# Transformer layer with attention, pooling features and a gated feed-forward block

A Trainium2 kernel in Tile, and a series of changes to it. Each change is traced through the code, then its result is given.

The kernel runs one layer on 544 token columns, 512 of a prompt and 32 of eight samples with four tokens each. In the projections and the feed-forward products each fp32 operand is split into an F32R high part (scalar engine) and a low part (vector engine), and each product is three matmuls that accumulate in PSUM. The generators `prompt_steps`, `sample_steps` and `u_out` are advanced between projection steps, so attention and pooling work lies between the projection matmuls. The gate and up products go through `Winograd`: `load` fetches blocks of a pair of weight tiles and forms two of the sums with accumulating DMAs, `high` and `prep` form the other sums and split the operands a few units ahead, and seven block products per pair accumulate in the PSUM tiles `X`, `Y` and `Z`. Waits derived from the accesses to each tile, together with a fixed number of slots per tag, order the engines and the DMAs.

## The inputs

The reference program's inputs, by name, type and shape:

~~~text
x_prompt: float32 [1, 512, 2048]
x_sample: float32 [8, 4, 2048]
cache_k: float32 [1, 8, 2048, 16, 64]
cache_v: float32 [1, 8, 2048, 16, 64]
state_pool: float32 [1, 8, 15, 1024]
rel_bias: float32 [32, 16]
norm_mix: float32 [1, 2048]
w_in: float32 [1, 2048, 4096]
w_pool: float32 [1, 4, 256, 256]
pool_scale: float32 [1, 1024]
w_out: float32 [1, 2048, 2048]
norm_ffn: float32 [1, 2048]
w_gate: float32 [1, 2048, 5632]
w_up: float32 [1, 2048, 5632]
w_down: float32 [1, 5632, 2048]
norm_final: float32 [2048]
~~~

## The kernel

This version passes the check below. Parts that the changes do not touch are left out, as marked.

~~~python
import math
from collections import deque
from contextlib import ExitStack
import numpy as np
import concourse.bass as bass
import concourse.tile as tile
from concourse import mybir
F32 = mybir.dt.float32
F32R = mybir.dt.float32r
AF = mybir.ActivationFunctionType
ALU = mybir.AluOpType
AX = mybir.AxisListType
PSUM = bass.MemoryType.PSUM
DRAM = bass.MemoryType.DRAM
P = 128
DM = 2048
KT = DM // P
SEQ = 512
DB, DT = 8, 4
NS = DB * DT
TOK = SEQ + NS
HALF = TOK // 2
H, DH = 16, 64
FF = 5632
NFF = FF // P
NB = 32
WC = 2048
EPS = 1e-6
NEG = -1.0e30
CONFIGS = ((128, 1), (512, 4), (2048, 16))
POOL_W = (2, 4, 8, 16)
PST = 15
KEYS = [i for i in range(WC - 512) if i % 16 < DT] + list(range(WC - 512, WC))
NK = len(KEYS)
NJ = NK // P
NL = NK + NS
HL = NL // 2
NK1 = HL - NS
PIECE = 2048
U_ORDER = [6, 7, 4, 5, 2, 3, 0, 1]
CHUNK = 12
F_ORDER = list(range(12)) + list(range(22, 34)) + list(range(12, 21)) + list(range(34, 37)) + [21] + list(range(37, 44))
def bucket(d):
    if d < NB // 2:
        return max(d, 0)
    v = np.log(np.float32(d) / np.float32(NB // 2)) / np.float32(math.log(WC / (NB // 2))) * np.float32(NB // 2)
    return min(NB // 2 + int(v), NB - 1)
def mult(d):
    return sum(1 for w, s in CONFIGS if 0 <= d <= w and d % s == 0)
def split12(x):
    m, e = np.frexp(np.float64(x))
    hi = np.ldexp(np.round(m * 4096) / 4096, e)
    return np.float32(hi), np.float32(np.float64(x) - hi)
# ... lines 54 to 96 left out
class Stream:
    def __init__(self, nc, pool, units, width, ahead_dma, ahead_prep, held):
        self.nc, self.pool, self.units, self.width = nc, pool, units, width
        self.ahead_dma, self.ahead_prep, self.held = ahead_dma, ahead_prep, held
        self.nd = self.nh = self.np = self.nu = 0
        self.lead = 1
        self.raw, self.parts = {}, {}
    def load(self, upto):
        while self.nd < min(len(self.units), upto):
            ap = self.units[self.nd]
            t = self.pool.tile([P, self.width, P], F32, tag="raw", name="raw", bufs=self.ahead_dma)
            self.nc.sync.dma_start(t[:, :ap.shape[1]], ap)
            self.raw[self.nd] = (t, ap.shape[1])
            self.nd += 1
    def prep(self, upto):
        nc = self.nc
        bufs = self.ahead_prep + self.held + 1
        upto = min(len(self.units), upto)
        while self.np < upto:
            while self.nh < min(len(self.units), self.np + 1 + self.lead):
                self.load(self.nh + 1)
                t, n = self.raw.pop(self.nh)
                hi = self.pool.tile([P, self.width, P], F32R, tag="whi", name="whi", bufs=bufs)
                nc.scalar.activation(hi[:, :n], t[:, :n], AF.Copy)
                self.parts[self.nh] = (t, hi, n)
                self.nh += 1
            t, hi, n = self.parts[self.np]
            lo = self.pool.tile([P, self.width, P], F32R, tag="wlo", name="wlo", bufs=bufs - 1)
            nc.vector.tensor_sub(lo[:, :n], t[:, :n], hi[:, :n].bitcast(F32))
            self.parts[self.np] = (hi, lo, n)
            self.np += 1
    def next(self):
        self.prep(self.nu + 1 + self.ahead_prep)
        self.load(self.np + self.ahead_dma)
        return self.take()
    def take(self):
        r = self.parts.pop(self.nu)
        self.nu += 1
        return r
def program(ctx, tc, a):
    nc = tc.nc
    ctx.enter_context(tc.manual_schedule())
    def pool(name, side="left", **k):
        return tc.tile_pool(name=name, bufs=1, side=side, **k)
    cst = ctx.enter_context(pool("cst"))
    dr = ctx.enter_context(tc.tile_pool(name="dr", bufs=1, space=DRAM))
    pacc = ctx.enter_context(tc.tile_pool(name="pacc", bufs=1, space=PSUM))
    dma = nc.sync.dma_start
    gains = cst.tile([P, 3, KT], F32, name="gains")
    nc.scalar.dma_start(gains, a["gains"])
    ident = cst.tile([P, P], F32, name="ident")
    nc.scalar.dma_start(ident, a["ident"])
    ones = cst.tile([P, 1], F32, name="ones")
    nc.gpsimd.memset(ones, 1.0 / DM)
    fd = dr.tile([H, 640], F32, name="fd")
    mixd = [dr.tile([P, TOK], F32, name=f"mixd{i}") for i in range(KT)]
    x1d = [dr.tile([P, TOK], F32, name=f"x1d{i}") for i in range(KT)]
    def two(t):
        return t.rearrange("p (a b) -> p a b", a=2)
    def acc_tile():
        return pacc.tile([P, 2, 512], F32, tag="acc", name="acc", bufs=2)
    def mm3(acc, wh, wl, xh, xl, i, kt, start, stop):
        for h in range(2):
            c = slice(h * HALF, (h + 1) * HALF)
            o = acc[:, h, :HALF]
            nc.tensor.matmul(o, wh[:, i, :], xh[:, kt, c], start=start, stop=False)
            nc.tensor.matmul(o, wh[:, i, :], xl[:, kt, c], start=False, stop=False)
            nc.tensor.matmul(o, wl[:, i, :], xh[:, kt, c], start=False, stop=stop)
    eps = cst.tile([P, 1], F32, name="eps")
    nc.gpsimd.memset(eps, EPS)
    first = cst.tile([P, 1], F32, name="first")
    nc.scalar.activation(first, eps, AF.Copy)
    def inv_rms_steps(pool, ssum, banks, out=None):
# ... lines 170 to 176 left out
        v, s, r = (pool.tile([P, len(cols)], F32, name=x, tag=x) for x in ("rv", "rs", "rr"))
# ... lines 178 to 194 left out
    def inv_rms(*args):
        for _ in inv_rms_steps(*args):
            pass
    UW = 4
    NU = KT // UW
# ... lines 200 to 218 left out
    hH = hp_.tile([P, KT, TOK], F32R, name="hH")
    hL = hp_.tile([P, KT, TOK], F32R, name="hL")
    rinv = hp_.tile([P, TOK], F32, name="rinv")
    ep = pa.enter_context(pool("ep"))
    psx = ExitStack()
    pS = psx.enter_context(tc.tile_pool(name="pS", bufs=1, space=PSUM))
    qT, kT, vT, spl = {}, {}, {}, {}
    def q_out(hp, acc):
        qT[hp] = ep.tile([P, TOK], F32, name="qT", tag="tA")
        nc.vector.scalar_tensor_tensor(two(qT[hp]), acc[:, :, :HALF], DH ** -0.5, two(rinv), op0=ALU.mult, op1=ALU.mult)
    def k_out(hp, acc):
        kT[hp] = ep.tile([P, TOK], F32, name="kT", tag="tB")
        nc.vector.tensor_mul(two(kT[hp]), acc[:, :, :HALF], two(rinv))
        dma(a["k"][hp], kT[hp])
    def project(acc):
        for u in range(NU):
            wh, wl, _ = ws.next()
            for i in range(UW):
                kt = UW * u + i
                mm3(acc, wh, wl, hH, hL, i, kt, kt == 0, kt == KT - 1)
                yield
    accq, acck = acc_tile(), acc_tile()
    with pool("st", side="right") as sp:
        rb33 = sp.tile([NB + 1, H], F32, name="rb33")
        nc.gpsimd.memset(rb33, 1.0)
        nc.scalar.dma_start(rb33[:NB], a["rel_bias"])
        c33 = sp.tile([NB + 1, 640], F32, name="c33")
        nc.scalar.dma_start(c33, a["c33"])
        f_sb = ep.tile([H, 640], F32, name="f_sb", tag="pm")
        ssum = sp.tile([P, TOK], F32, name="ssum")
        xts = [None] * KT
        def load_x(lo, hi):
            for kt in range(lo, hi):
                xts[kt] = sp.tile([P, TOK], F32, name="xt", tag="xt", bufs=KT)
                dma(xts[kt], a["xT"][kt])
        def norm_step(kt):
            x = xts[kt]
            gcol = gains[:, 0, kt:kt + 1]
            nc.scalar.activation(hH[:, kt, :], x, AF.Copy, scale=gcol)
            nc.vector.scalar_tensor_tensor(hL[:, kt, :], x, gcol, hH[:, kt, :].bitcast(F32), op0=ALU.mult,
                                           op1=ALU.subtract)
        def square_step(kt):
            if kt == 0:
                nc.scalar.activation(ssum, xts[kt], AF.Square)
            else:
                sq = sp.tile([P, TOK], F32, name="sq", tag="sq", bufs=2)
                nc.scalar.activation(sq, xts[kt], AF.Square)
                nc.vector.tensor_add(ssum, ssum, sq)
# ... lines 267 to 277 left out
        for u in range(NU):
            wq, wk = ws.take(), ws.take()
            for i in range(UW):
# ... lines 281 to 292 left out
                if kt == 8:
                    fps = pS.tile([P, 512], F32, tag="S", name="fps")
# ... lines 295 to 302 left out
        accv = pS.tile([P, 2, 512], F32, tag="samp", name="accv")
        racc = [pS.tile([P, 512], F32, tag=t, name="racc") for t in "ST"]
# ... lines 305 to 323 left out
    NBUF = 3
    loaded = deque()
    state = {"n": 0}
    rb4 = at.tile([P, H], F32, name="rb4")
    delta = at.tile([P, DT], F32, name="delta")
    bohR = at.tile([P, NL], F32R, name="bohR")
    browR = at.tile([16, NL], F32R, name="browR")
    selR = at.tile([16, P], F32R, name="selR")
    vmask = at.tile([P, 4, P], F32, name="vmask")
    sel64 = at.tile([P, 64], F32, name="sel64")
    btH = at.tile([P, 4, P], F32R, name="btH")
    btL = at.tile([P, 4, P], F32R, name="btL")
    qz = [at.tile([P, 2, 160], F32, name=f"qz{i}") for i in range(4)]
    qd = [at.tile([P, 2, 32], F32, name=f"qd{i}") for i in range(4)]
    kn = [at.tile([P, NS], F32, name=f"kn{i}") for i in range(4)]
    vn = [at.tile([P, P], F32, name=f"vn{i}") for i in range(4)]
    pt7 = at.tile([P, P], F32, name="pt7")
    rbH = at.tile([P, H], F32R, name="rbH")
    rbL = at.tile([P, H], F32R, name="rbL")
    kvp = [ra.enter_context(pool("kvp", side="right"))]
    def load_piece():
        n = state["n"]
        if n < len(pieces) and len(loaded) < NBUF:
            src = pieces[n]
            t = kvp[0].tile([P, PIECE], F32, tag="kv", name="kv", bufs=NBUF)
            w = src.shape[1] * src.shape[2]
            v = t[:, :w].rearrange("p (c k) -> p c k", c=src.shape[1])
            dma(v, src)
            loaded.append(v)
            state["n"] = n + 1
    for t in qz + qd + vn + [pt7]:
        nc.gpsimd.memset(t, 0.0)
    def setup_steps():
# ... lines 357 to 359 left out
        stage = kvp[0].tile([P, PIECE], F32, tag="kv", name="kv", bufs=NBUF)
# ... lines 361 to 386 left out
    def v_out(hp, acc):
        vT[hp] = at.tile([P, TOK], F32, name="vT", tag="vT", bufs=2)
        nc.vector.tensor_mul(two(vT[hp]), acc[:, :, :HALF], two(rinv))
        dma(a["v"][hp], vT[hp])
    ths = {}
    def bias_load(hp):
        ths[hp] = []
        for s in range(2):
            t = at.tile([P, SEQ], F32, name="th", tag=f"th{s}")
            dma(t, bass.AP(tensor=fd.tensor, offset=fd.offset + (2 * hp + s) * 640, ap=[[1, P], [1, SEQ]]))
            ths[hp].append(t)
    bias_load(0)
    def spread(hp):
        q, k = qT.pop(hp), kT.pop(hp)
        p = hp % 4
        for hl in range(2):
            r = slice(64 * hl, 64 * hl + 64)
            qs = q[r, SEQ:].rearrange("p (h b t) -> p h b t", h=2, b=4)
            z = qz[p][r].rearrange("p h (b c) -> p h b c", b=4)[:, :, :, 4 * hl:4 * hl + 4]
            nc.vector.tensor_copy(z, qs)
            d = qd[p][r].rearrange("p h (b c) -> p h b c", b=4)[:, :, :, 4 * hl:4 * hl + 4]
            nc.vector.tensor_copy(d, qs)
        nc.vector.tensor_copy(kn[p], k[:, SEQ:])
        spl[hp] = q, k
    def prompt_steps(hp):
        v = vT.pop(hp)
        qk = spl.pop(hp)
        qh, kh, ql, kl = (at.tile([P, SEQ], F32R, name=n, tag=n) for n in ("qh", "kh", "ql", "kl"))
# ... lines 415 to 423 left out
        pt = pS.tile([P, 4, P], F32, tag="S", name="tps")
        for j in range(4):
            nc.tensor.transpose(pt[:, j], v[:, j * P:(j + 1) * P], ident)
        vtok = at.tile([P, 4, P], F32, name="vtok", tag="vtok")
        nc.vector.tensor_copy(vtok, pt)
        yield
        pt = pS.tile([P, 4, P], F32, tag="T", name="tps")
# ... lines 431 to 433 left out
        ptt = [at.tile([P, 3, SEQ], F32, name="ptt", tag=f"ptt{s}") for s in range(2)]
        probs, sms = {}, {}
        def scores(i):
            w = (i + 1) * P
            c = slice(i * P, (i + 1) * P)
            ps = [pS.tile([P, 512], F32, tag=t, name="S") for t in "ST"]
# ... lines 440 to 443 left out
            for s in range(2):
                prob = at.tile([P, SEQ], F32, name="prob", tag="prob", bufs=4)
                sm = at.tile([P, 4], F32, name="sm", tag="sm", bufs=4)
# ... lines 447 to 451 left out
        def scaled(n):
            w = (n // 2 + 1) * P
            sm = sms.pop(n)
            nc.vector.reciprocal(sm[:, 3:4], sm[:, 2:3])
            nc.vector.tensor_scalar(probs[n][:, :w], probs[n][:, :w], sm[:, 3:4], None, op0=ALU.mult)
        def turned(n):
            i, s = divmod(n, 2)
            prob = probs.pop(n)
            pt = pS.tile([P, 4, P], F32, tag="ST"[s], name="tps")
            for j in range(i + 1):
                nc.tensor.transpose(pt[:, j], prob[:, j * P:(j + 1) * P], ident)
            m = min(i + 1, 3)
            nc.vector.tensor_copy(ptt[s][:, :m, i * P:(i + 1) * P], pt[:, :m])
            if i == 3:
                nc.scalar.activation(ptt[s][:, 1, :P], pt[:, 3], AF.Copy)
        for i in range(5):
            if i < 4:
# ... lines 469 to 481 left out
        po = pS.tile([P, 512], F32, tag="S", name="O")
        for j in range(4):
            for s in range(2):
                rhs = ptt[s][:, j, j * P:] if j < 3 else ptt[s][:, 1, :P]
                nc.tensor.matmul(po[64 * s:64 * s + 64, j * P:], vtok[:, j, 64 * s:64 * s + 64], rhs,
                                 start=(j == 0), stop=(j == 3), skip_group_check=True)
            if j % 2:
                yield
        m = at.tile([P, SEQ], F32, name="mp", tag="mp")
        nc.vector.tensor_copy(tiles4(m), tiles4(po)[:, :, ::-1])
        dma(mixd[hp][:, :SEQ], m)
        yield
    def sample_steps(g):
        ps = pS.tile([P, 2, 512], F32, tag="samp", name="SS")
        par = [(2 * g + hpl) % 4 for hpl in range(2)]
        for kh in range(2):
            o = ps[:, kh, :HL]
            ks = slice(kh * HL, (kh + 1) * HL)
            nc.tensor.matmul(o, btH[:, g], bohR[:, ks], start=True, stop=False, skip_group_check=True)
            if kh:
                for c in range(4):
                    nc.tensor.matmul(ps[32 * c:32 * c + 32, 1, NK1:HL], qd[par[c // 2]][:, c % 2],
                                     kn[par[c // 2]], start=False, stop=False, skip_group_check=True)
            for bl in range(4):
                kv = loaded.popleft()
                for c in range(4):
                    nc.tensor.matmul(ps[32 * c:32 * c + 32, kh, :kv.shape[2]],
                                     qz[par[c // 2]][:, c % 2, 32 * bl:32 * bl + 32], kv[:, c],
                                     start=False, stop=False, skip_group_check=True)
                load_piece()
                yield 1
            nc.tensor.matmul(o, btL[:, g], bohR[:, ks], start=False, stop=False, skip_group_check=True)
            nc.tensor.matmul(o, selR, browR[:, ks], start=False, stop=True, skip_group_check=True)
            yield
        yield
        sm = at.tile([P, 4], F32, name="sm", tag="sms", bufs=2)
        prob = at.tile([P, NL], F32, name="sprob", tag="sprob")
        nc.vector.tensor_reduce(sm[:, 0:1], ps[:, :, :HL], axis=AX.XY, op=ALU.max)
        nc.vector.tensor_scalar(sm[:, 1:2], sm[:, 0:1], -1.0, None, op0=ALU.mult)
        yield
        nc.scalar.activation(prob.rearrange("p (a b) -> p a b", a=2), ps[:, :, :HL], AF.Exp, bias=sm[:, 1:2],
                             accum_out=sm[:, 2:3])
        yield
        yield
        nc.vector.reciprocal(sm[:, 3:4], sm[:, 2:3])
        nc.vector.tensor_scalar(prob, prob, sm[:, 3:4], None, op0=ALU.mult)
        yield
        yield
        ptr = at.tile([P, NJ, P], F32, name="ptr", tag="ptr")
        for half in range(2):
            pt = pS.tile([P, 4, P], F32, tag="T", name="tps")
            for jj in range(4):
                j = 4 * half + jj
                if j < NJ:
                    nc.tensor.transpose(pt[:, jj], prob[:, j * P:(j + 1) * P], ident)
                else:
                    nc.tensor.transpose(pt[:NS, jj], prob[:, j * P:], ident)
            if half == 0:
                nc.vector.tensor_copy(ptr[:, :4], pt)
            else:
                nc.vector.tensor_copy(ptr[:, 4:], pt[:, :3])
                nc.vector.tensor_copy(pt7[:NS], pt[:NS, 3])
            yield
        pot = pS.tile([P, 2, 512], F32, tag="samp", name="SO")
        po = pot[:, 0]
        for j in range(NJ + 1):
            kv = loaded.popleft() if j < NJ else None
            for c in range(4):
                l = (ptr[:, j] if j < NJ else pt7)[:, 32 * c:32 * c + 32]
                if j < NJ:
                    r = kv.rearrange("p c (b f) -> p c b f", b=DB)[:, c // 2, 4 * (c % 2):4 * (c % 2) + 4]
                else:
                    r = vn[par[c // 2]][:, None, :].to_broadcast([P, 4, P])
                nc.tensor.matmul(po[32 * c:32 * c + 32, :].rearrange("p (b f) -> p b f", b=4), l, r,
                                 start=(j == 0), stop=(j == NJ), skip_group_check=True)
            if j < NJ:
                load_piece()
            yield 1
        vm = at.tile([P, 4, P], F32, name="vm", tag="vm")
        yield
        nc.vector.tensor_mul(vm, po.rearrange("p (b f) -> p b f", b=4), vmask)
        for _ in range(3):
            yield
        for b in range(4):
            nc.tensor.matmul(pot[:, 1, :64], vm[:, b], sel64, start=(b == 0), stop=(b == 3))
        m = at.tile([P, 64], F32, name="ms", tag="ms")
        nc.vector.tensor_copy(m, pot[:, 1, :64])
# ... lines 569 to 572 left out
    PAD = 16
    psc = ep.tile([P, 8], F32, name="psc")
    rcnt = ep.tile([P, 16], F32, name="rcnt")
    sts = {}
    def state_load(ft):
        sts[ft] = ep.tile([P, DB, PST], F32, name="st", tag="st")
        dma(sts[ft], a["state"][:, ft])
    def u_out(ft, acc):
        g, w = ft // 2, POOL_W[ft // 2]
        st = sts.pop(ft)
        u = ep.tile([P, PAD + TOK], F32, name="u", tag="tA")
        nc.gpsimd.memset(u[:, :PAD], 0.0)
        nc.vector.tensor_mul(two(u[:, PAD:]), acc[:, :, :HALF], two(rinv))
        dma(a["pp"][ft], u[:, PAD + SEQ - PST:PAD + SEQ])
        yield
        uc = ep.tile([P, DB, PST + DT], F32, name="uc", tag="uc")
# ... lines 589 to 595 left out
        z = ep.tile([P, TOK], F32, name="z", tag="tB")
        cur, sh, lvl = u, 1, 0
        while sh < w:
            lo = PAD - (w - 2 * sh)
            nxt = ep.tile([P, PAD + SEQ], F32, name="ps", tag=f"ps{lvl % 2}")
# ... lines 601 to 609 left out
        while sh < w:
            lo = PST - (w - 2 * sh)
            nxt = ep.tile([P, DB, PST + DT], F32, name="ss", tag=f"ss{lvl % 2}")
# ... lines 613 to 617 left out
        if ft % 2 == 0:
            zH[g] = ep.tile([P, 2, TOK], F32R, name="zH", tag="zH")
            zL[g] = ep.tile([P, 2, TOK], F32R, name="zL", tag="zL")
# ... lines 621 to 623 left out
    def pool_load(g):
        wpp[g] = ep.tile([P, 2, 256], F32, name="wpr", tag="wpr")
        dma(wpp[g], a["w_pool"][:, g])
    def pool_weights(g):
        raw = wpp[g]
        wH = ep.tile([P, 2, 256], F32R, name="wpH", tag="wpH")
        wL = ep.tile([P, 2, 256], F32R, name="wpL", tag="wpL")
        nc.scalar.activation(wH, raw, AF.Copy)
        nc.vector.tensor_sub(wL, raw, wH.bitcast(F32))
        wpp[g] = (wH, wL)
    def pool_out(g, psum, done):
# ... lines 635 to 637 left out
        for n in range(2):
            m = ep.tile([P, TOK], F32, name="pm", tag="pm")
            for h in range(2):
                o = psum[0].tile([P, 512], F32, tag="ST"[h] if psum[1] == 1 else "T", name="pout", bufs=psum[1])[:, :HALF]
# ... lines 642 to 650 left out
                yield
    def run(gen, n=10 ** 6):
        r = 0
        for _ in range(n):
            r = next(gen, -1)
            if r == -1:
                return -1
        return r or 0
    def finish(queue):
        while queue:
            run(queue.pop())
    SPAN = 3 * KT
    S_FROM, S_TO = 2 * SPAN, 28 * KT
    S_STEPS, P_STEPS = 4 * 16, 36
    clock = {"d": SPAN, "s": 0, "p": 0}
    samples = deque()
    setup = setup_steps()
    prompt = []
    def tick(lo, hi):
        clock["d"] += 1
        d = clock["d"]
        if d < S_FROM and d % 3 == 0:
            run(setup, 1)
        if d == S_FROM:
            run(setup)
        while prompt and clock["p"] < (d - lo) * P_STEPS / (hi - lo):
            clock["p"] += 1
            if run(prompt[0], 1) < 0:
                prompt.pop()
        while samples and clock["s"] < (d - S_FROM) * S_STEPS / (S_TO - S_FROM):
            r = run(samples[0], 1)
            if r < 0:
                samples.popleft()
            elif r == 0:
                break
            clock["s"] += 1
    for hp in range(8):
        for out in (q_out, k_out, v_out):
            acc = accv
            if hp:
                acc = acc_tile()
                for _ in project(acc):
                    tick(SPAN * hp, SPAN * hp + SPAN - 2)
            if hp or out is v_out:
                out(hp, acc)
        finish(prompt)
        clock["p"] = 0
        spread(hp)
        prompt.append(prompt_steps(hp))
# ... lines 700 to 705 left out
    def to_dram(kt, m):
        dma(mixd[kt], m)
    def mix_in(kt, t):
        nc.scalar.activation(mH[:, kt], t, AF.Copy)
        nc.vector.tensor_sub(mL[:, kt], t, mH[:, kt].bitcast(F32))
    staged = deque()
    def mix_load():
        if mixes:
            kt = mixes.popleft()
            t = mx.tile([P, TOK], F32, name="mst", tag="mt", bufs=5)
            dma(t, mixd[kt])
            staged.append((kt, t))
# ... lines 718 to 722 left out
    for n, ft in enumerate(u_order):
        if n == 6:
# ... lines 725 to 731 left out
            mH = mp.tile([P, KT, TOK], F32R, name="mH")
            mL = mp.tile([P, KT, TOK], F32R, name="mL")
            pp[:] = [pb.enter_context(tc.tile_pool(name="pw", bufs=1, space=PSUM)), 2]
# ... lines 735 to 737 left out
        acc = acc_tile()
        for i, _ in enumerate(project(acc)):
            tick(8 * SPAN, 8 * SPAN + 3 * KT)
            if pools and run(pools[0], 1) < 0:
                pools.popleft()
            if staged and i % 2 and (n > 6 or i > 5):
                mix_in(*staged.popleft())
                mix_load()
        if n % 2 == 0:
# ... lines 747 to 749 left out
        pools.append(u_out(ft, acc))
        run(pools[0], 1)
        if n % 2:
            pools.append(pool_out(ft // 2, pp, to_dram if n < 4 else mix_in))
    m_order = list(range(8)) + [8 + f for f in u_order]
    HK = KT // 2
    B11, B21, T2, T1, T3, T4 = range(6)
    bH = bL = None
    HF = NFF // 2
    class Winograd:
        P1, P2, P6, P5, P7, P4, P3 = range(7)
        ORDER = (P2, P6, P5, P7, P1, P4, P3)
        def __init__(self, pairs, raw, ops, sums, out):
            self.pairs, self.raw, self.ops, self.sums, self.out = pairs, raw, ops, sums, out
            seq = [(0, self.P1)]
            for i in range(len(pairs)):
                for p in self.ORDER:
                    seq.append((i + 1, p) if p == self.P1 else (i, p))
            self.seq = [x for x in seq if x[0] < len(pairs)]
            self.np = self.nh = self.nl = 0
            self.q, self.s, self.parts, self.bank, self.cp = {}, {}, {}, {}, {}
            self.later = deque()
        def load(self, upto):
            while self.nl < min(upto, len(self.pairs)):
                i = self.nl
                for what in ("a11", "a12", "s1", "s3", "a22"):
                    for u in range(2):
                        self.load_unit(i, what, u)
                self.nl += 1
        def load_unit(self, i, what, u):
            if (i, what, u) in self.q:
                return
            pool, tag, bufs = self.raw[{(0, "a12"): "a11", (1, "a11"): "a12"}.get((i, what), what)]
            t = pool.tile([P, UW, P], F32, name=what, tag=tag, bufs=bufs)
            w, n0, n1 = self.pairs[i]
            def part(r, c):
                k = (HK if c == 2 else 0) + UW * u
                return w[n1 if r == 2 else n0][:, k:k + UW, :]
            terms = {"a11": ((1, 1),), "a12": ((1, 2),), "a22": ((2, 2),), "s1": ((2, 1), (2, 2)),
                     "s3": ((2, 1), (1, 1))}[what]
            dma(t, part(*terms[0]))
            for x in terms[1:]:
                nc.gpsimd.dma_start(t, part(*x), accum_op=ALU.add)
            self.q[i, what, u] = t
        def prep(self, upto):
            upto = min(upto, 2 * len(self.seq))
            while self.np < upto:
                while self.nh < min(2 * len(self.seq), self.np + 2) and self.ready(self.nh):
                    self.high()
                x, hi = self.parts[self.np]
                lo = wpa.tile([P, UW, P], F32R, tag="wlo", name="wlo", bufs=4)
                nc.vector.tensor_sub(lo, x, hi.bitcast(F32))
                self.parts[self.np] = (hi, lo)
                self.np += 1
        def ready(self, n):
            (i, p), u = self.seq[n // 2], n % 2
            return p in (self.P1, self.P2) or i < self.nl
        def high(self):
            if True:
                (i, p), u = self.seq[self.nh // 2], self.nh % 2
                r = lambda what: self.q[i, what, u]
                new = lambda tag: self.sums.tile([P, UW, P], F32, name=tag, tag=tag, bufs=2)
                if p == self.P1:
                    x = r("a11")
                elif p == self.P2:
                    x = r("a12")
                elif p == self.P6:
                    x = self.s[i, u] = new("s2")
                    nc.vector.tensor_add(x, r("s1"), self.q.pop((i, "a11", u)))
                elif p == self.P5:
                    x = self.q.pop((i, "s1", u))
                elif p == self.P7:
                    x = self.q.pop((i, "s3", u))
                elif p == self.P4:
                    x = self.q.pop((i, "a22", u))
                else:
                    x = new("s4")
                    nc.vector.tensor_add(x, self.q.pop((i, "a12", u)), self.s.pop((i, u)))
                hi = wpa.tile([P, UW, P], F32R, tag="whi", name="whi", bufs=5)
                nc.scalar.activation(hi, x, AF.Copy)
                self.parts[self.nh] = (x, hi)
                self.nh += 1
        def run(self, between=None):
            for n, (i, p) in enumerate(self.seq):
                if p == self.P1:
                    self.load(i + 2)
                name = {self.P2: "Y", self.P5: "Z", self.P3: "Z"}.get(p, "X")
                start = p in (self.P1, self.P2, self.P5)
                if start:
                    self.bank[i, name] = pC.tile([P, 512], F32, name=name, tag=name, bufs=2 if name == "X" else 1)
                o = self.bank[i, name][:, :HALF]
                bh, bl = self.ops(p)
                for u in range(2):
                    self.prep(2 * n + u + 3)
                    ahead = self.nh - 1
                    if self.later and self.seq[ahead // 2][1] not in (self.P6, self.P7, self.P3):
                        self.later.popleft()()
                    wh, wl = self.parts.pop(2 * n + u)
                    for j in range(UW):
                        k = UW * u + j
                        first, last = start and k == 0, k == HK - 1
                        nc.tensor.matmul(o, wh[:, j], bh[:, k], start=first, stop=False, skip_group_check=True)
                        nc.tensor.matmul(o, wh[:, j], bl[:, k], start=False, stop=False, skip_group_check=True)
                        nc.tensor.matmul(o, wl[:, j], bh[:, k], start=False, stop=last, skip_group_check=True)
                if between:
                    between(n)
                self.out(self, i, p, o)
    fc = ExitStack()
    pC = None
    gd = [dr.tile([P, 2, TOK], F32, name=f"gd{i}") for i in range(HF)]
    pairs = [(a[w], p, p + HF) for p in range(HF) for w in ("w_gate", "w_up")]
    raws = {"a11": (wpa, "raw", 4)}
    ops = {}
    cur = {}
    def ff_out(wn, i, p, o):
        if p == wn.P1:
            cur[i] = (fp if i % 4 == 0 else mx).tile([P, 2, TOK], F32, name="gu", tag="h" if i % 2 == 0 else "t")
        r = cur[i]
        c = lambda x, y: r[:, x, y * HALF:(y + 1) * HALF]
        if p in (wn.P1, wn.P6, wn.P7):
            t = fp.tile([P, HALF], F32, name="cp", tag=f"cp{p}")
            nc.scalar.activation(t, o, AF.Copy)
            wn.cp[i, p] = t
        if p == wn.P2:
            nc.vector.tensor_add(c(0, 0), o, wn.cp.pop((i, wn.P1)))
        elif p == wn.P7:
            nc.vector.scalar_tensor_tensor(c(1, 1), wn.bank[i, "Z"][:, :HALF], -1.0, wn.cp.pop((i, wn.P7)),
                                           op0=ALU.mult, op1=ALU.subtract)
        elif p == wn.P4:
            nc.scalar.activation(c(1, 0), o, AF.Copy, scale=-1.0)
        elif p == wn.P3:
            nc.vector.tensor_add(c(0, 1), o, wn.cp.pop((i, wn.P6)))
            for n in range(2):
                wn.later.append(lambda n=n: nc.vector.tensor_mul(r[:, n], r[:, n], rinv2))
            if i % 2 == 0:
                wn.later.append(lambda: nc.scalar.activation(r, r, AF.Silu))
            else:
                g = cur.pop(i - 1)
                del cur[i]
                for n in range(2):
                    wn.later.append(lambda n=n: nc.vector.tensor_mul(g[:, n], g[:, n], r[:, n]))
                wn.later.append(lambda: dma(gd[i // 2], g))
    xs = {}
    nts = [nt for i in range(HK) for nt in (i, i + HK)]
    def load_x2(n):
        if n < KT:
            xs[n] = mx.tile([P, TOK], F32, name="xr", tag="mt", bufs=5)
            dma(xs[n], a["xT"][nts[n]])
    later = deque()
    def flush(n=10 ** 6):
        while later and n:
            later.popleft()()
            n -= 1
    wn = Winograd(pairs, raws, lambda p: ops[p], None, ff_out)
    load_x2(0)
    for n, nt in enumerate(nts):
# ... lines 906 to 921 left out
        if bH is None:
# ... lines 923 to 925 left out
            bH = [bp.tile([P, HK, HALF], F32R, name=f"bH{i}", tag=f"bH{i}") for i in range(6)]
            bL = [bp.tile([P, HK, HALF], F32R, name=f"bL{i}", tag=f"bL{i}") for i in range(6)]
            rinv2 = bp.tile([P, TOK], F32, name="rinv2")
            ssum2 = bp.tile([P, TOK], F32, name="ssum2")
        if n == KT - 1:
            wn.prep(3)
        x1 = mx.tile([P, TOK], F32, name="x1", tag="mt", bufs=5)
        nc.vector.tensor_add(two(x1), acc[:, :, :HALF], two(xs.pop(n)))
        dma(x1d[nt], x1)
        if n % 2 == 0:
            h = mx.tile([P, 2, TOK], F32, name="h", tag="h")
        later.append(lambda n=n, nt=nt, h=h, x1=x1:
                     nc.scalar.activation(h[:, n % 2], x1, AF.Copy, scale=gains[:, 1, nt:nt + 1]))
        def square(n=n, x1=x1):
            if n == 0:
                nc.scalar.activation(ssum2, x1, AF.Square)
            else:
                sq = mx.tile([P, TOK], F32, name="sq2", tag="mt", bufs=5)
                nc.scalar.activation(sq, x1, AF.Square)
                later.append(lambda: nc.vector.tensor_add(ssum2, ssum2, sq))
        later.append(square)
        if n % 2:
            t = mx.tile([P, 4, HALF], F32, name="t", tag="t")
            q = lambda i, j, h=h: h[:, i, j * HALF:(j + 1) * HALF]
            subs = [(q(0, 0), 1.0, q(0, 1)), (q(1, 1), -1.0, t[:, 0]), (q(1, 1), 1.0, q(0, 1)), (q(1, 0), -1.0, t[:, 1])]
            xs6 = [q(0, 0), q(1, 0), t[:, 1], t[:, 0], t[:, 2], t[:, 3]]
            k = n // 2
            high = lambda b, k=k, x=xs6: nc.scalar.activation(bH[b][:, k], x[b], AF.Copy)
            low = lambda b, k=k, x=xs6: nc.vector.tensor_sub(bL[b][:, k], x[b], bH[b][:, k].bitcast(F32))
            sub = lambda i, s=subs, t=t: nc.vector.scalar_tensor_tensor(t[:, i], *s[i], op0=ALU.mult, op1=ALU.subtract)
            todo = [(high, B11), (high, B21), (sub, 0), (sub, 1), (low, B11), (low, B21), (high, T2), (high, T1),
                    (low, T2), (low, T1), (sub, 2), (sub, 3), (high, T3), (high, T4), (low, T3), (low, T4)]
            later.extend([lambda f=f, x=x: f(x) for f, x in todo])
    flush(8)
    wn.prep(4)
    flush(3)
    pb.close()
    fp = fc.enter_context(pool("fp", side="right"))
    pC = fc.enter_context(tc.tile_pool(name="pC", bufs=1, space=PSUM))
    for w in ("a12", "s1", "s3", "a22"):
        raws[w] = (fp, w, 4)
    wn.sums = fp
    wn.load(1)
    b22H = fp.tile([P, HK, HALF], F32R, name="b22H")
    b22L = fp.tile([P, HK, HALF], F32R, name="b22L")
    for p, n in ((wn.P1, B11), (wn.P2, B21), (wn.P6, T2), (wn.P5, T1), (wn.P7, T3), (wn.P4, T4)):
        ops[p] = (bH[n], bL[n])
    ops[wn.P3] = (b22H, b22L)
    b22 = {}
    rms = deque()
    def between(n):
        if n in (1, 2):
            flush(5)
        if n == 3:
            racc = acc_tile()
            rms.append(inv_rms_steps(fp, ssum2, (racc[:, 0], racc[:, 1]), rinv2))
        if rms and run(rms[0], 1) < 0:
            rms.popleft()
        if 1 <= n < 5:
            for k in (2 * n - 2, 2 * n - 1):
                b22[k] = mx.tile([P, HALF], F32, name="b22", tag="mt", bufs=5)
                dma(b22[k], x1d[HK + k][:, HALF:])
        if 3 <= n < 7:
            for k in (2 * n - 6, 2 * n - 5):
                gcol = gains[:, 1, HK + k:HK + k + 1]
                nc.scalar.activation(b22H[:, k], b22[k], AF.Copy, scale=gcol)
                nc.vector.scalar_tensor_tensor(b22L[:, k], b22[k], gcol, b22H[:, k].bitcast(F32), op0=ALU.mult,
                                               op1=ALU.subtract)
    ws2 = Stream(nc, wpa, [a["w_down"][nt][:, k:k + UW, :] for c, n in chunks[:-1] for nt in range(KT)
                           for k in range(c, c + n, UW)], UW, 4, 2, 2)
    parts = {}
    def load_g(ci):
# ... lines 998 to 1000 left out
        def split():
            f, t, (gH, gL) = staged.popleft()
            nc.scalar.activation(gH[:, f], t, AF.Copy)
            return lambda: nc.vector.tensor_sub(gL[:, f], t, gH[:, f].bitcast(F32))
        low = None
        for f in range(n):
            if f % UW == 0:
                b = 3 * (ci % 2) + f // UW
                groups.append(tuple(bp.tile([P, UW, TOK], F32R, name=f"g{x}{b}", tag=f"b{x}{b}") for x in "HL"))
            t = mx.tile([P, TOK], F32, name="gst", tag="mt", bufs=5)
# ... lines 1011 to 1013 left out
            if low:
                low()
                low = None
            if len(staged) > 2:
                low = split()
            yield
        while low or staged:
            if low:
                low()
            low = split() if staged else None
            yield
    g0 = load_g(0)
    N1 = len(wn.seq)
    def between1(n):
        between(n)
        if n == N1 - 2:
            ws2.load(4)
        if n >= N1 - 8:
            run(g0, 1)
    wn.run(between1)
    ws2.prep(2)
    fc.close()
    fq = ctx.enter_context(pool("fq", side="right"))
    pac2 = ctx.enter_context(tc.tile_pool(name="pac2", bufs=1, space=PSUM))
    x2 = fq.tile([P, KT, TOK], F32, name="x2")
    ssum3 = fq.tile([P, TOK], F32, name="ssum3")
    flip = [0]
    def acc4():
        flip[0] ^= 1
        if flip[0]:
            return pac2.tile([P, 2, 512], F32, tag="acc2", name="acc2", bufs=2)
        return acc_tile()
    lastw, lastr = {}, {}
    def last_load(nt):
        if nt < KT:
            lastr[nt] = wpa.tile([P, UW, P], F32, tag="raw", name="raw", bufs=4)
            dma(lastr[nt], a["w_down"][nt][:, chunks[-1][0]:, :])
    def last_high(nt):
        if nt < KT:
            if nt % 4 == 0:
                b = (1, 2, 4, 5)[nt // 4]
                lastw[nt // 4] = [bp.tile([P, 17, P], F32R, name=f"w{x}{b}", tag=f"b{x}{b}") for x in "HL"]
            nc.scalar.activation(lastw[nt // 4][0][:, nt % 4 * UW:(nt % 4 + 1) * UW], lastr[nt], AF.Copy)
    def last_low(nt):
        if nt < KT:
            h, l = (x[:, nt % 4 * UW:(nt % 4 + 1) * UW] for x in lastw[nt // 4])
            nc.vector.tensor_sub(l, lastr.pop(nt), h.bitcast(F32))
# ... lines 1061 to 1088 left out
    def scaled(rinv3, h, nt, n):
        o = x2[:, nt:nt + n, h * HALF:(h + 1) * HALF]
        nc.vector.tensor_mul(o, o, rinv3[:, None, :].to_broadcast([P, n, HALF]))
        dma(a["y"][nt:nt + n, :, h * HALF:(h + 1) * HALF].rearrange("n p c -> p n c"), o)
    for h in range(2):
        c = slice(h * HALF, (h + 1) * HALF)
        for nt in range(KT):
# ... lines 1096 to 1112 left out
            else:
                sq = fq.tile([P, HALF], F32, name="sq3", tag="sq3", bufs=2)
# ... lines 1115 to 1126 left out
def kernel(**inputs):
# ... lines 1128 to 1131 left out
    def tiles(w):
        k, n = w.shape
        return con(w.reshape(k // P, P, n // P, P).transpose(2, 1, 0, 3))
# ... lines 1135 to 1156 left out
    a = {n: nc.dram_tensor(n, v.shape, mybir.dt.from_np(v.dtype), kind="ExternalInput").ap() for n, v in ins.items()}
    for n, s in outs.items():
        a[n] = nc.dram_tensor(n, s, F32, kind="ExternalOutput").ap()
# ... lines 1160 to 1171 left out
~~~

## The check

Each version is built for the chip and then run in the instruction-level simulator with its race detector on. The run must end, and the outputs must be finite and agree with the reference within bounds. A version can fail by a data race (a PSUM bank conflict among them), a semaphore race, a deadlock, NaN or inf, wrong values, a read of memory that it has not written, or a refusal by the build. The simulator fills memory that was never written with NaN and refuses most reads of bytes that still belong to an earlier tile. Tile gives a tile its slot at its first write; tiles of one tag take their slots in the order in which the code first writes them, while other ready work may be reordered; a deadlock over slots is found when the kernel is built.

## Change 1, to the kernel above

~~~diff
--- before.py
+++ after.py
@@ -788,8 +788,9 @@
             terms = {"a11": ((1, 1),), "a12": ((1, 2),), "a22": ((2, 2),), "s1": ((2, 1), (2, 2)),
                      "s3": ((2, 1), (1, 1))}[what]
             dma(t, part(*terms[0]))
-            for x in terms[1:]:
-                nc.gpsimd.dma_start(t, part(*x), accum_op=ALU.add)
+            if i:
+                for x in terms[1:]:
+                    nc.gpsimd.dma_start(t, part(*x), accum_op=ALU.add)
             self.q[i, what, u] = t
         def prep(self, upto):
             upto = min(upto, 2 * len(self.seq))
@@ -815,7 +816,12 @@
                     x = r("a12")
                 elif p == self.P6:
                     x = self.s[i, u] = new("s2")
-                    nc.vector.tensor_add(x, r("s1"), self.q.pop((i, "a11", u)))
+                    if i == 0:
+                        nc.vector.tensor_add(r("s1"), r("s1"), r("a22"))
+                    nc.vector.tensor_add(x, r("s1"), r("a11"))
+                    if i == 0:
+                        nc.vector.tensor_add(r("s3"), r("s3"), r("a11"))
+                    del self.q[i, "a11", u]
                 elif p == self.P5:
                     x = self.q.pop((i, "s1", u))
                 elif p == self.P7:
~~~

For the first Winograd pair, the accumulating `nc.gpsimd` DMAs are skipped, and the P6 branch of `high` completes `s1` and `s3` in place with vector adds of `a22` and `a11`. Two things are to be checked: whether `s1`, `s3` and `a22` of that pair are loaded before these adds read them, and whether P5 and P7 split `s1` and `s3` only after the adds.

`terms` lists block (2, 1) first for both `s1` and `s3`, so the single `dma` leaves block 21 in each, and `a22` holds block 22. `wn.load(1)` comes before `wn.run(between1)` and sets `nl` to 1. The earlier `wn.prep(4)` covers units 0 to 3, which are P1 and P2; at unit 4, (0, P6), `ready` requires `i < self.nl` and stops it. All three loads are therefore traced before the adds, and each add waits for the DMA into the tile it reads. `a22` stays in `self.q` until P4, and `a11` until the `del` behind the last add.

`high` takes units in `seq` order: P6 is units 4 and 5, P5 is 6 and 7, P7 is 8 and 9. For each `u`, P6 makes `s1` = 21 + 22, then `s2` = `s1` + 11, then `s3` = 21 + 11. These are the sums that `terms` names. P5 and P7 pop those same tiles later, so their `nc.scalar.activation(hi, x, AF.Copy)` and `nc.vector.tensor_sub(lo, x, hi.bitcast(F32))` read completed sums. No tile or slot is added.

Verdict: it passes the check.

Result: the version passed the check.

## Change 2, to the kernel above

~~~diff
--- before.py
+++ after.py
@@ -556,7 +556,8 @@
                                  start=(j == 0), stop=(j == NJ), skip_group_check=True)
             if j < NJ:
                 load_piece()
-            yield 1
+            if j % 2:
+                yield 2
         vm = at.tile([P, 4, P], F32, name="vm", tag="vm")
         yield
         nc.vector.tensor_mul(vm, po.rearrange("p (b f) -> p b f", b=4), vmask)
@@ -683,7 +684,7 @@
                 samples.popleft()
             elif r == 0:
                 break
-            clock["s"] += 1
+            clock["s"] += r
     for hp in range(8):
         for out in (q_out, k_out, v_out):
             acc = accv
@@ -772,8 +773,8 @@
         def load(self, upto):
             while self.nl < min(upto, len(self.pairs)):
                 i = self.nl
-                for what in ("a11", "a12", "s1", "s3", "a22"):
-                    for u in range(2):
+                for u in range(2):
+                    for what in ("a11", "a12", "a21", "a22"):
                         self.load_unit(i, what, u)
                 self.nl += 1
         def load_unit(self, i, what, u):
@@ -782,14 +783,8 @@
             pool, tag, bufs = self.raw[{(0, "a12"): "a11", (1, "a11"): "a12"}.get((i, what), what)]
             t = pool.tile([P, UW, P], F32, name=what, tag=tag, bufs=bufs)
             w, n0, n1 = self.pairs[i]
-            def part(r, c):
-                k = (HK if c == 2 else 0) + UW * u
-                return w[n1 if r == 2 else n0][:, k:k + UW, :]
-            terms = {"a11": ((1, 1),), "a12": ((1, 2),), "a22": ((2, 2),), "s1": ((2, 1), (2, 2)),
-                     "s3": ((2, 1), (1, 1))}[what]
-            dma(t, part(*terms[0]))
-            for x in terms[1:]:
-                nc.gpsimd.dma_start(t, part(*x), accum_op=ALU.add)
+            k = (HK if what[2] == "2" else 0) + UW * u
+            dma(t, w[n1 if what[1] == "2" else n0][:, k:k + UW, :])
             self.q[i, what, u] = t
         def prep(self, upto):
             upto = min(upto, 2 * len(self.seq))
@@ -803,7 +798,7 @@
                 self.np += 1
         def ready(self, n):
             (i, p), u = self.seq[n // 2], n % 2
-            return p in (self.P1, self.P2) or i < self.nl
+            return p not in (self.P6, self.P7, self.P4) or i < self.nl
         def high(self):
             if True:
                 (i, p), u = self.seq[self.nh // 2], self.nh % 2
@@ -814,17 +809,21 @@
                 elif p == self.P2:
                     x = r("a12")
                 elif p == self.P6:
-                    x = self.s[i, u] = new("s2")
-                    nc.vector.tensor_add(x, r("s1"), self.q.pop((i, "a11", u)))
+                    s1, x = new("s1"), new("s2")
+                    nc.vector.tensor_add(s1, r("a21"), r("a22"))
+                    nc.vector.tensor_sub(x, s1, r("a11"))
+                    self.s[i, 1, u], self.s[i, 2, u] = s1, x
                 elif p == self.P5:
-                    x = self.q.pop((i, "s1", u))
+                    x = self.s.pop((i, 1, u))
                 elif p == self.P7:
-                    x = self.q.pop((i, "s3", u))
+                    x = new("s3")
+                    nc.vector.tensor_sub(x, r("a11"), r("a21"))
+                    del self.q[i, "a21", u], self.q[i, "a11", u]
                 elif p == self.P4:
                     x = self.q.pop((i, "a22", u))
                 else:
-                    x = new("s4")
-                    nc.vector.tensor_add(x, self.q.pop((i, "a12", u)), self.s.pop((i, u)))
+                    x = new("s3")
+                    nc.vector.tensor_sub(x, self.q.pop((i, "a12", u)), self.s.pop((i, 2, u)))
                 hi = wpa.tile([P, UW, P], F32R, tag="whi", name="whi", bufs=5)
                 nc.scalar.activation(hi, x, AF.Copy)
                 self.parts[self.nh] = (x, hi)
@@ -873,10 +872,9 @@
         if p == wn.P2:
             nc.vector.tensor_add(c(0, 0), o, wn.cp.pop((i, wn.P1)))
         elif p == wn.P7:
-            nc.vector.scalar_tensor_tensor(c(1, 1), wn.bank[i, "Z"][:, :HALF], -1.0, wn.cp.pop((i, wn.P7)),
-                                           op0=ALU.mult, op1=ALU.subtract)
+            nc.vector.tensor_add(c(1, 1), wn.bank[i, "Z"][:, :HALF], wn.cp.pop((i, wn.P7)))
         elif p == wn.P4:
-            nc.scalar.activation(c(1, 0), o, AF.Copy, scale=-1.0)
+            nc.scalar.activation(c(1, 0), o, AF.Copy)
         elif p == wn.P3:
             nc.vector.tensor_add(c(0, 1), o, wn.cp.pop((i, wn.P6)))
             for n in range(2):
@@ -947,12 +945,12 @@
         if n % 2:
             t = mx.tile([P, 4, HALF], F32, name="t", tag="t")
             q = lambda i, j, h=h: h[:, i, j * HALF:(j + 1) * HALF]
-            subs = [(q(0, 0), 1.0, q(0, 1)), (q(1, 1), -1.0, t[:, 0]), (q(1, 1), 1.0, q(0, 1)), (q(1, 0), -1.0, t[:, 1])]
+            subs = [(0, q(0, 1), q(0, 0)), (1, q(1, 1), t[:, 0]), (2, q(1, 1), q(0, 1)), (3, q(1, 0), t[:, 1])]
             xs6 = [q(0, 0), q(1, 0), t[:, 1], t[:, 0], t[:, 2], t[:, 3]]
             k = n // 2
             high = lambda b, k=k, x=xs6: nc.scalar.activation(bH[b][:, k], x[b], AF.Copy)
             low = lambda b, k=k, x=xs6: nc.vector.tensor_sub(bL[b][:, k], x[b], bH[b][:, k].bitcast(F32))
-            sub = lambda i, s=subs, t=t: nc.vector.scalar_tensor_tensor(t[:, i], *s[i], op0=ALU.mult, op1=ALU.subtract)
+            sub = lambda i, s=subs, t=t: nc.vector.tensor_sub(t[:, s[i][0]], s[i][1], s[i][2])
             todo = [(high, B11), (high, B21), (sub, 0), (sub, 1), (low, B11), (low, B21), (high, T2), (high, T1),
                     (low, T2), (low, T1), (sub, 2), (sub, 3), (high, T3), (high, T4), (low, T3), (low, T4)]
             later.extend([lambda f=f, x=x: f(x) for f, x in todo])
@@ -962,7 +960,7 @@
     pb.close()
     fp = fc.enter_context(pool("fp", side="right"))
     pC = fc.enter_context(tc.tile_pool(name="pC", bufs=1, space=PSUM))
-    for w in ("a12", "s1", "s3", "a22"):
+    for w in ("a12", "a21", "a22"):
         raws[w] = (fp, w, 4)
     wn.sums = fp
     wn.load(1)
~~~

Sample value steps yield every second piece with weight 2, and the Winograd stage loads plain `a11`, `a12`, `a21`, `a22`, forms all sums on the vector engine and changes several signs. Two things are to be checked: whether the signs in `high`, `subs` and `ff_out` together yield the true product, and whether `a11`, now held until P7, leaves its tags enough slots for later loads.

`high` makes s1 = a21 + a22, s2 = s1 − a11, s3 = a11 − a21 and, for P3, a12 − s2. `subs` makes T1 = B12 − B11, T2 = B22 − T1, T3 = B22 − B12 and B21 − T2. Since T2 − T3 = B11, bank `X` after P7 holds a21·B11 + a22·T2. P4 adds a22·(B21 − T2), giving C21 with scale 1; adding `Z` = s1·T1 instead gives C22. For C12, s1 cancels because T1 + T2 = B22, leaving a11·B12 + a12·B22.

`raw` has 4 slots: pair 0's `a11` and `a12` fill them, and from pair 2 on each pair's `a11` takes two. `self.load(3)` at n = 5 gives pair 2's `a11` the slots of pair 0's `a11`, last read by P7, whose units 8 and 9 were formed at n = 2 and 3. Pair 2's `a12` takes the slots of pair 1's `a11`, freed by (1, P7), which reads only blocks loaded at n = 0; the `b22` DMAs of n = 1 to 4 stand ahead of the waiting load. Later, (k − 1, P7) stands directly before (k, P1).

With `NJ` = 7, yields at j = 1, 3, 5, 7 count 4 · 2 = 8, so a group still counts 16 and `S_STEPS` fits.

Verdict: it passes the check.

Result: the version passed the check.

## Change 3, to the kernel above

~~~diff
--- before.py
+++ after.py
@@ -788,8 +788,9 @@
             terms = {"a11": ((1, 1),), "a12": ((1, 2),), "a22": ((2, 2),), "s1": ((2, 1), (2, 2)),
                      "s3": ((2, 1), (1, 1))}[what]
             dma(t, part(*terms[0]))
-            for x in terms[1:]:
-                nc.gpsimd.dma_start(t, part(*x), accum_op=ALU.add)
+            if i:
+                for x in terms[1:]:
+                    nc.gpsimd.dma_start(t, part(*x), accum_op=ALU.add)
             self.q[i, what, u] = t
         def prep(self, upto):
             upto = min(upto, 2 * len(self.seq))
~~~

For the first Winograd pair, `load_unit` no longer issues the accumulating `nc.gpsimd` DMAs, so each tile gets only the first entry of `terms`; later pairs are unchanged. Two things are to be checked: whether `s1` of pair 0 holds the sum of both its blocks when P6 and P5 read it, and whether `s3` of pair 0 does so when P7 reads it.

`terms` for `s1` is ((2, 1), (2, 2)), and `dma(t, part(*terms[0]))` writes block 21 only. With `i` = 0 the loop over `terms[1:]` is skipped, and no other line writes these tiles. P6 then forms `s2` = 21 + 11, and P5 pops `s1` = 21; block 22 is missing from both.

`s3` also starts with (2, 1), so P7 pops block 21 without block 11. Let D = B22 − B12. `subs` puts −(D + B11) in `T2`, D in `T3` and D + B11 − B21 in `T4`. Bank `X`, negated after P4, should be A21·B11 + A22·B21. It is that plus A11·D − A22·(D + B11). Likewise `c(1, 1)` becomes A21·B12 + A11·D, with A22·B22 gone.

`c(0, 0)` does not use the sums, and in `c(0, 1)` the `s1` terms cancel. Row 1 of the pair is gate tile `p + HF` = 22, wrong in all 544 columns. It passes through `AF.Silu` and the product with up into `gd[0]`, then the down projection, so prompt and sample activations are both wrong.

Verdict: it gives wrong values.

Result: the version gave wrong values.

~~~text
output 0 (1, 512, 2048): relative error 1.017e-01 (under 2e-2 is asked for); farthest at (0, 10, 1724): -1.1033626794815063 for -1.8401453495025635
output 1 (8, 4, 2048): relative error 8.446e-02 (under 2e-2 is asked for); farthest at (4, 0, 563): -0.7078221440315247 for -1.1599074602127075
output 2 (1, 1, 512, 16, 64): relative error 4.494e-07 (under 2e-2 is asked for); farthest at (0, 0, 209, 12, 19): 1.865710735321045 for 1.865707516670227
output 3 (1, 1, 512, 16, 64): relative error 4.517e-07 (under 2e-2 is asked for); farthest at (0, 0, 312, 10, 20): 2.3611059188842773 for 2.361102819442749
output 4 (1, 1, 15, 1024): relative error 4.465e-07 (under 2e-2 is asked for); farthest at (0, 0, 6, 339): -2.0045058727264404 for -2.0045034885406494
[cut]
~~~

## Change 4, on top of change 1

~~~diff
--- before.py
+++ after.py
@@ -761,11 +761,11 @@
         ORDER = (P2, P6, P5, P7, P1, P4, P3)
         def __init__(self, pairs, raw, ops, sums, out):
             self.pairs, self.raw, self.ops, self.sums, self.out = pairs, raw, ops, sums, out
-            seq = [(0, self.P1)]
+            seq = [(0, self.P1), (0, self.P2), (1, self.P1), (1, self.P2)]
             for i in range(len(pairs)):
                 for p in self.ORDER:
                     seq.append((i + 1, p) if p == self.P1 else (i, p))
-            self.seq = [x for x in seq if x[0] < len(pairs)]
+            self.seq = [x for n, x in enumerate(seq) if x[0] < len(pairs) and x not in seq[:n]]
             self.np = self.nh = self.nl = 0
             self.q, self.s, self.parts, self.bank, self.cp = {}, {}, {}, {}, {}
             self.later = deque()
@@ -804,7 +804,8 @@
                 self.np += 1
         def ready(self, n):
             (i, p), u = self.seq[n // 2], n % 2
-            return p in (self.P1, self.P2) or i < self.nl
+            needs = {self.P1: "a11", self.P2: "a12", self.P6: "a22"}
+            return p not in needs or (i, needs[p], u) in self.q
         def high(self):
             if True:
                 (i, p), u = self.seq[self.nh // 2], self.nh % 2
@@ -971,6 +972,9 @@
     for w in ("a12", "s1", "s3", "a22"):
         raws[w] = (fp, w, 4)
     wn.sums = fp
+    for w in ("a11", "a12"):
+        for u in range(2):
+            wn.load_unit(1, w, u)
     wn.load(1)
     b22H = fp.tile([P, HK, HALF], F32R, name="b22H")
     b22L = fp.tile([P, HK, HALF], F32R, name="b22L")
@@ -1035,7 +1039,7 @@
         if n == N1 - 2:
             ws2.load(4)
         if n >= N1 - 8:
-            run(g0, 1)
+            run(g0, 2)
     wn.run(between1)
     ws2.prep(2)
     fc.close()
~~~

The first two pairs' P1 and P2 products move to the front of `seq`, `ready` tests `self.q`, pair 1's `a11` and `a12` load earlier, and `g0` advances two steps per call. Two things are to be checked: whether both pairs' open accumulators fit the `X` and `Y` banks, and whether loads issued by `self.load(3)` at pair 1's P1 get slots without waiting on work behind them.

`X` has `bufs=2`, one bank each: pair 0 holds one from index 0 to its P4 at index 7, pair 1 the other from index 2, and pair 2 opens at index 12. `Y` has one bank; pair 0's P2 is read out after index 1, before pair 1's P2 at index 3. The accumulators fit.

At n = 2, (1, P1) calls `self.load(3)`. Tag `a12` has 4 slots, all held by pair 1's `a11` and `a12` tiles, so the DMA into pair 2's first `a12` waits. Under the kernel's `tc.manual_schedule()` every engine issues its instructions in the order written, so later `nc.sync` DMAs stay behind it, among them `dma(b22[k], ...)` of `between(2)`, k = 2 and 3.

Pair 1's `a11` is last read by the P6 add of units 18 and 19; unit 18 is issued in `prep(18)`, at n = 7. `between(4)` puts `nc.vector.scalar_tensor_tensor(b22L[:, k], ...)` for k = 2 ahead of it, and `tc.manual_schedule()` keeps the vector engine in that written order too. That instruction needs `b22[2]`, whose DMA stands behind the `a12` load, and that load waits for a slot which the add behind this instruction would be the first to free. The circle is closed.

Verdict: it deadlocks.

Result: the version deadlocked.

~~~text
DeadlockException: Deadlock detected!
Tile a12_9052 (needed by I-9053, InstDMACopy from kernel.py::790) is waiting for a slot of tag 'a12' (without tag= or offset=, a tile's tag is its name) of pool 'fp' (bufs=4); all of that tag's slots are held by a11_8937, a11_8939, a12_8941, a12_8943.
If the tiles on a line above must be live at the same time, raise bufs= for their tag or give some of them another tag.
  line 1170, in kernel: with tile.TileContext(nc) as tc, ExitStack() as ctx:
~~~

## Change 5, on top of change 1

~~~diff
--- before.py
+++ after.py
@@ -761,11 +761,11 @@
         ORDER = (P2, P6, P5, P7, P1, P4, P3)
         def __init__(self, pairs, raw, ops, sums, out):
             self.pairs, self.raw, self.ops, self.sums, self.out = pairs, raw, ops, sums, out
-            seq = [(0, self.P1)]
+            seq = [(0, self.P1), (0, self.P2), (1, self.P1), (1, self.P2)]
             for i in range(len(pairs)):
                 for p in self.ORDER:
                     seq.append((i + 1, p) if p == self.P1 else (i, p))
-            self.seq = [x for x in seq if x[0] < len(pairs)]
+            self.seq = [x for n, x in enumerate(seq) if x[0] < len(pairs) and x not in seq[:n]]
             self.np = self.nh = self.nl = 0
             self.q, self.s, self.parts, self.bank, self.cp = {}, {}, {}, {}, {}
             self.later = deque()
@@ -804,7 +804,8 @@
                 self.np += 1
         def ready(self, n):
             (i, p), u = self.seq[n // 2], n % 2
-            return p in (self.P1, self.P2) or i < self.nl
+            needs = {self.P1: "a11", self.P2: "a12", self.P6: "a22"}
+            return p not in needs or (i, needs[p], u) in self.q
         def high(self):
             if True:
                 (i, p), u = self.seq[self.nh // 2], self.nh % 2
@@ -837,8 +838,10 @@
                 self.nh += 1
         def run(self, between=None):
             for n, (i, p) in enumerate(self.seq):
-                if p == self.P1:
+                if p == self.P1 and i != 1:
                     self.load(i + 2)
+                if (i, p) == (0, self.P4):
+                    self.load(3)
                 name = {self.P2: "Y", self.P5: "Z", self.P3: "Z"}.get(p, "X")
                 start = p in (self.P1, self.P2, self.P5)
                 if start:
@@ -1035,7 +1038,7 @@
         if n == N1 - 2:
             ws2.load(4)
         if n >= N1 - 8:
-            run(g0, 1)
+            run(g0, 2)
     wn.run(between1)
     ws2.prep(2)
     fc.close()
~~~

P1 and P2 of the first two pairs lead `seq`, `ready` tests `self.q`, `self.load(3)` moves from pair 1's P1 to pair 0's P4, and `g0` advances two steps per call. Two things are to be checked: whether pair 2's loads get slots without waiting on work queued behind them, and whether `load_g` rewrites `bH` and `bL` slots only after their last matmuls.

`seq` begins (0, P1), (0, P2), (1, P1), (1, P2), (0, P6), (0, P5), (0, P7), (0, P4), (0, P3), (1, P6), so `self.load(3)` is issued at n = 7. Pair 2's `a11`, `s1`, `s3` and `a22` take slots of pair 0's tiles, whose last reads `prep` issued by n = 6. All 4 slots of `a12` hold pair 1's `a11` and `a12`; two free after the (1, P6) adds, units 18 and 19, issued at n = 7 and 8. Those need pair 1's `s1`, loaded at n = 0. The `b22` splits ahead of them on the vector queue use DMAs from n = 1 to 4, ahead of `self.load(3)`. Nothing they need is behind the waiting load. `ready` tests the tile that P1 or P2 reads, and for P6 `a22`, which `load` brings last.

With `CHUNK` = 12, `load_g(0)` reuses tags 0, 1 and 2: `B11`, `B21`, `T2`. Their last matmuls are at N1 − 9, N1 − 6 and N1 − 5. At two steps per call, steps 0, 4 and 8 create the groups at N1 − 8, N1 − 6 and N1 − 4, each call following that index's matmuls. Every write waits only on matmuls already issued.

Verdict: it passes the check.

Result: the version passed the check.

## Change 6, on top of change 2

~~~diff
--- before.py
+++ after.py
@@ -488,7 +488,7 @@
             if j % 2:
                 yield
         m = at.tile([P, SEQ], F32, name="mp", tag="mp")
-        nc.vector.tensor_copy(tiles4(m), tiles4(po)[:, :, ::-1])
+        nc.vector.tensor_copy(m, po)
         dma(mixd[hp][:, :SEQ], m)
         yield
     def sample_steps(g):
@@ -556,8 +556,7 @@
                                  start=(j == 0), stop=(j == NJ), skip_group_check=True)
             if j < NJ:
                 load_piece()
-            if j % 2:
-                yield 2
+            yield 1
         vm = at.tile([P, 4, P], F32, name="vm", tag="vm")
         yield
         nc.vector.tensor_mul(vm, po.rearrange("p (b f) -> p b f", b=4), vmask)
@@ -684,7 +683,7 @@
                 samples.popleft()
             elif r == 0:
                 break
-            clock["s"] += r
+            clock["s"] += 1
     for hp in range(8):
         for out in (q_out, k_out, v_out):
             acc = accv
~~~

The prompt output is copied from `po` to `m` without reversing columns within each tile, and the sample value loop again yields 1 per piece with `clock["s"]` rising by 1. Two things are to be checked: whether the columns written to `mixd[hp]` are in the token order its readers expect, and whether the yields counted in `clock["s"]` match `S_STEPS` so that `samples` finishes in time.

`bias_load` reads `th` with `ap=[[1, P], [1, SEQ]]`, so row p, column c is entry p + c. The columns of `prob` are keys in ascending order, because `turned` transposes them tile by tile and `po` contracts them with `vtok`, the plain transpose of `v`. A bias over query minus key is constant along p + c only if the query falls as p rises, so the rows of `prob` are queries in descending order within a tile of 128.

`turned` makes those rows the columns `i * P:(i + 1) * P` of `ptt`, and `po` keeps them. `nc.vector.tensor_copy(m, po)` no longer turns them round. `mix_load` and `mix_in` copy `mixd` straight into `mH`, and `x1` adds `xT` in token order. Column 0 thus receives the attention of token 127, column 127 that of token 0, in all four tiles and for every `hp`. Prompt activations come out wrong; the line writes only `:SEQ`, so sample columns are untouched.

The clock holds: 8 score yields and 8 value yields make 16 per group, and four groups make `S_STEPS` = 64.

Verdict: it gives wrong values.

Result: the version gave wrong values.

~~~text
output 0 (1, 512, 2048): relative error 1.728e-01 (under 2e-2 is asked for); farthest at (0, 0, 1705): 1.2221870422363281 for 3.8078553676605225
output 1 (8, 4, 2048): relative error 6.571e-07 (under 2e-2 is asked for); farthest at (3, 1, 555): -1.0061829090118408 for -1.00618577003479
output 2 (1, 1, 512, 16, 64): relative error 4.494e-07 (under 2e-2 is asked for); farthest at (0, 0, 209, 12, 19): 1.865710735321045 for 1.865707516670227
output 3 (1, 1, 512, 16, 64): relative error 4.517e-07 (under 2e-2 is asked for); farthest at (0, 0, 312, 10, 20): 2.3611059188842773 for 2.361102819442749
output 4 (1, 1, 15, 1024): relative error 4.465e-07 (under 2e-2 is asked for); farthest at (0, 0, 6, 339): -2.0045058727264404 for -2.0045034885406494
[cut]
~~~
